# A change to a kernel

A Trainium2 kernel in raw Bass. Each change is traced through the code before it is run; then its result is given, and at the end why.

## The inputs

From the reference program:

~~~python
D_MODEL = 1024
BATCH = 1
SEQ = 256
DEPTH = 2
CHUNK = 64
Q_BLOCK = 128
RMS_EPS = 1e-6
SUBLN_EPS = 1e-5
D_MIX = D_MODEL
D_FF = 4 * D_MODEL
DA_WIDTH = D_MIX // 4
DA_V = 64
DA_HEADS = DA_WIDTH // DA_V
DA_QK = DA_V // 2
MLA_WIDTH = D_MIX // 4
MLA_V = 64
MLA_HEADS = MLA_WIDTH // MLA_V
MLA_NOPE = 64
MLA_ROPE = 32
MLA_Q_LORA = D_MODEL // 4
MLA_KV_LORA = D_MODEL // 8
ROPE_THETA = 10000.0
SSM_WIDTH = D_MIX - DA_WIDTH - MLA_WIDTH
SSM_HEAD_DIM = 64
SSM_HEADS = SSM_WIDTH // SSM_HEAD_DIM
SSM_GROUPS = 2
SSM_STATE = 64
CONV_WIDTH = 4
CONV_CH = SSM_WIDTH + 2 * SSM_GROUPS * SSM_STATE
IN_SIZES = (DA_WIDTH, DA_WIDTH, DA_WIDTH, MLA_Q_LORA, MLA_KV_LORA, MLA_ROPE, SSM_WIDTH, CONV_CH, SSM_HEADS)
D_IN = sum(IN_SIZES)
DEPTH_2 = 1
HEAD_DIM = 64
D_RWKV = D_MODEL // 2
RWKV_HEADS = D_RWKV // HEAD_DIM
DECAY_LORA = 64
ICL_LORA = 64
GATE_LORA = 128
RWKV_GN_EPS = 64e-5
D_MOBA = D_MODEL // 2
MOBA_HEADS = D_MOBA // HEAD_DIM
MOBA_BLOCK = 256
MOBA_TOPK = 3
def setup_inputs(seed=0):
    out = dict(first_inputs(seed))
    for name, value in second_inputs(seed + 1).items():
        if name != "x":
            out[name + "_2"] = value
    return out
def setup_inputs(seed=0):
    import zlib
    import numpy as np
    out = dict(_drawn_inputs(seed))
    spreads = {}
    factors = {'diff_lambda': 4.063,
     'diff_subln_g': 149.075,
     'mla_q_norm_g': 31.306,
     'mla_kv_norm_g': 28.959,
     'conv_b': 3.45,
     'ssm_norm_g': 118.792,
     'rwkv_w2_2': 4.917,
     'rwkv_a0_2': 6.912,
     'rwkv_k_k_2': 4.683,
     'rwkv_k_a_2': 3.62,
     'rwkv_ln_w_2': 4.846,
     'rwkv_ln_b_2': 8.0,
     'ssm_a_re_2': 200.0,
     'ssm_glu_b_2': 22.533,
     'gate_b_2': 4.346,
     'router_group_b_2': 8.0,
     'router_expert_b_2': 20.848,
     'ln2_b_2': 2.735,
     'ssm_a_im_2': 32.008,
     'ssm_b_re_2': 37.88,
     'ssm_b_im_2': 44.027,
     'ssm_c_re_2': 37.696,
     'ssm_c_im_2': 38.648,
     'ssm_log_dt_2': 32.568}
    for name, (base, spread) in spreads.items():
        noise = np.random.default_rng([zlib.crc32(name.encode()), seed]).standard_normal(out[name].shape)
        drawn = base * np.exp(spread * noise) if base else spread * noise
        out[name] = jnp.asarray(drawn.astype(out[name].dtype))
    for name, factor in factors.items():
        out[name] = (out[name] * factor).astype(out[name].dtype)
    return out
~~~

## The kernel

This version passes the check below. Parts that the changes do not touch are left out, as marked.

~~~python
import math
import numpy as np
import concourse.bass as bass
from concourse import mybir
from concourse.alu_op_type import AluOpType as ALU
F32 = mybir.dt.float32
F32R = mybir.dt.float32r
I32 = mybir.dt.int32
ACT = mybir.ActivationFunctionType
AX = mybir.AxisListType.X
MULT, ADD, SUB, MAX, MIN = ALU.mult, ALU.add, ALU.subtract, ALU.max, ALU.min
P = 128
SEQ = 256
# ... lines 14 to 21 left out
TWO_PI = 2 * math.pi
ROUND = 1.5 * 2.0 ** 23
STEP = "step"
class Lane:
    def __init__(self, c, engine, e, sem):
        self.c, self.engine, self.e, self.sem, self.count = c, engine, e, sem, 0
    def mark(self, *name):
        self.count += 1
        if name:
            self.also(*name)
        return self.sem, 1
    def also(self, *name):
        assert name not in self.c.at, name
        self.c.at[name] = self.sem, self.count
    def wait_ge(self, *name):
        while name not in self.c.at:
            yield name
        self.wait_value(*self.c.at[name])
    def wait_own(self):
        self.wait_value(self.sem, self.count)
# ... lines 42 to 49 left out
        of = {"tensor": nc.tensor, "vector": nc.vector, "scalar": nc.scalar, "gpsimd": nc.gpsimd, "sync": nc.sync}
# ... lines 51 to 66 left out
    def take(self, pe, *name):
        i = self.numbers[self.taken % len(self.numbers)]
        self.taken += 1
        if i in self.inside:
            yield from pe.wait_ge("read", *self.inside[i])
        self.inside[i] = name
        self.place[name] = self.c.banks[i]
        return self.c.banks[i]
    def of(self, *name):
        return self.place[name]
# ... lines 77 to 88 left out
    def wait_ge(self, lane, name):
        while name not in self.index:
            yield name
        n = self.index[name]
        lane.wait_value(self.full[n % RING], 16 * (n // RING + 1))
# ... lines 94 to 124 left out
    for _ in range(count):
# ... lines 126 to 139 left out
        self.c, self.at, self.end = c, start, end
    def new(self, name, *shape, dtype=F32):
        n = int(np.prod(shape))
        self.at += -self.at % 8
        where = self.c.arena + 4 * self.at
        self.at += n
        assert self.at <= self.end, (name, self.at, self.end)
        return self.c.nc.alloc_sbuf_tensor_at(name, [P, *shape], dtype, offset=where, align_bytes=32).ap()
    def split(self, name, *shape):
        return self.new(name + "_hi", *shape, dtype=F32R), self.new(name + "_lo", *shape, dtype=F32R)
    def part(self, size=None):
# ... lines 151 to 153 left out
        self.at = start + size
# ... lines 155 to 158 left out
class Core:
    def __init__(self, nc, a):
        self.nc, self.a, self.at, self.stages = nc, a, {}, {}
        self.waited = {engine: {} for engine in ("tensor", "vector", "scalar", "gpsimd", "sync")}
        self.banks = [nc.alloc_psum_tensor(f"bank{i}", [P, 512], F32).ap() for i in range(8)]
        self.ring = WeightRing(self)
        self.x = nc.alloc_sbuf_tensor("x", [P, TT, D], F32).ap()
        self.identity, self.ones, self.head_sum = (nc.alloc_sbuf_tensor(name, [P, P], F32).ap()
# ... lines 167 to 181 left out
def split_rows(pe, bank, xT, w, width=256):
# ... lines 183 to 193 left out
def as_cols(bank):
    return bank.rearrange("p (j s) -> p j s", s=SEQ)
# ... lines 196 to 198 left out
    def of(self, n):
        return tuple(self.pieces[n][0](buffer) for buffer in self.pairs[n % len(self.pairs)])
# ... lines 201 to 235 left out
    for part in (c1, c2, c3):
# ... lines 237 to 239 left out
    dve.e.tensor_scalar(x, x, 3.1415925, -3.1415925, MIN, MAX).then_inc(*dve.mark(*key, "angle"))
# ... lines 241 to 247 left out
    act.e.activation(cos, x, ACT.Sin, scale=0.5).then_inc(*act.mark(*key, "half sine"))
# ... lines 249 to 262 left out
        ins = pool.e.memset(c.freq[:, j:j + 1], float(f))
# ... lines 264 to 277 left out
    c.angle, c.turn = mem.new("angle", TT, 16), mem.new("turn", TT, 16)
# ... lines 279 to 291 left out
        ins = dve.e.tensor_scalar(c.angle[:, t, :], c.freq, c.pos[:, t:t + 1], None, MULT)
    ins.then_inc(*dve.mark())
    yield from sincos_vector(dve, c.rope_cos, c.angle, c.turn, "rope")
def rope(c, dve, out, x, t, heads, scratch):
    cos = c.rope_cos[:, t:t + 1, :].to_broadcast([P, heads, 16])
    sin = c.rope_sin[:, t:t + 1, :].to_broadcast([P, heads, 16])
# ... lines 298 to 343 left out
    bank = yield from c.ada_banks.take(pe, "ada vectors", l)
# ... lines 345 to 347 left out
        part = s.acc[g % 2]
        for _ in range(KT):
            yield STEP
        yield from pe.wait_ge("ada", l, g, KT - 1)
        bank = yield from c.ada_banks.take(pe, "ada columns", l, g)
# ... lines 353 to 371 left out
        for _ in range(KT):
# ... lines 373 to 381 left out
    bank = c.ada_banks.of("ada vectors", l)
# ... lines 383 to 385 left out
        part = s.acc[g % 2]
# ... lines 387 to 401 left out
        bank = c.ada_banks.of("ada columns", l, g)
# ... lines 403 to 420 left out
            dve.e.tensor_tensor(half, c.ada_banks.of("ada gate", l, g, h), half, ADD).then_inc(*dve.mark("read", "ada gate", l, g, h))
# ... lines 422 to 426 left out
        ins = sumsq(dve, small[:, t:t + 1], x[:, t, :], work[:, t, :])
# ... lines 428 to 433 left out
        ins = act.e.activation(work[:, t, :], x[:, t, :], ACT.Copy, scale=small[:, t:t + 1])
# ... lines 435 to 437 left out
        bank = yield from banks.take(pe, *key, k0)
# ... lines 439 to 446 left out
        bank = banks.of(*key, k0)
# ... lines 448 to 456 left out
def modulated_cols_scalar(c, act, banks, hT, pair, scale, shift, *key):
    for k0 in (2, 6):
        yield from act.wait_ge(*key, k0)
        bank = banks.of(*key, k0)
        for k in (k0, k0 + 1):
            ins = act.e.activation(hT[:, k, :], bank[:, (k - k0) * SEQ:(k - k0 + 1) * SEQ], ACT.Identity,
                                   scale=scale[:, k:k + 1], bias=shift[:, k:k + 1])
# ... lines 464 to 507 left out
    for n, (kind, _, width) in enumerate(projection_units(s)):
        yield from pe.wait_ge("in", l, "low", n)
        bank = yield from c.proj_banks.take(pe, "in", l, n)
# ... lines 511 to 515 left out
    bank = yield from c.proj_banks.take(pe, "in", l, "dt")
# ... lines 517 to 523 left out
    for n, (kind, dst, _) in enumerate(units):
# ... lines 525 to 562 left out
        bank, dst = c.out_banks.of(*key, n, t)[:, 0:256], out[:, t, n * 256:(n + 1) * 256]
        ins = lane.e.activation(dst, bank, ACT.Copy) if lane.engine == "scalar" else lane.e.tensor_copy(dst, bank)
# ... lines 565 to 569 left out
        ins = sumsq(dve, small[:, t:t + 1], y[:, t, :], junk)
# ... lines 571 to 591 left out
    bank = yield from c.up_banks.take(pe, "up", l, n)
# ... lines 593 to 612 left out
def mlp_up_scalar(c, s, l, n):
# ... lines 614 to 621 left out
    act.e.activation(s.raw, s.raw, ACT.Square).then_inc(*act.mark("hidden raw", l, n))
# ... lines 623 to 625 left out
    act.e.activation(s.hidden[n % 2][0], s.raw, ACT.Copy).then_inc(*act.mark("hidden high", l, n))
    yield STEP
def mlp_scalar(c, s, l):
# ... lines 629 to 637 left out
    for t in range(TT):
        act.e.activation(s.mlp_work[:, t, 512:1024], c.banks[2 * t + 1], ACT.Copy).then_inc(*act.mark("mlp out", l, t, 1))
def mlp_up_vector(c, s, l, n):
# ... lines 641 to 645 left out
    dve.e.tensor_tensor(lo, s.raw, hi.bitcast(F32), SUB).then_inc(*dve.mark("hidden low", l, n))
# ... lines 647 to 668 left out
        ins = act.e.activation(scores[:, h, 0:keys], scores[:, h, 0:keys], ACT.Exp, bias=negmax[:, h:h + 1],
                               accum_out=total[:, h:h + 1])
    ins.then_inc(*act.mark(*key, "exp"))
def map_transposes_tensor(c, pe, banks, maps, n, t, *key):
    per = 4 // (t + 1)
    for h0 in range(0, n, per):
        bank = yield from banks.take(pe, *key, h0)
# ... lines 676 to 681 left out
    per = 4 // (t + 1)
# ... lines 683 to 688 left out
        ins = lane.e.activation(dst, src, ACT.Copy) if odd else lane.e.tensor_copy(dst, src)
# ... lines 690 to 698 left out
    pe, banks = c.diff.pe, c.diff_banks
# ... lines 700 to 715 left out
        bank = yield from banks.take(pe, "diff out", l, t)
# ... lines 717 to 740 left out
def diff_vector(c, s, l):
    dve, banks, lam, total = c.diff.dve, c.diff_banks, s.lam, s.d_total
# ... lines 743 to 749 left out
    dve.e.scalar_tensor_tensor(lam[:, 4:5], lam[:, 2:3], s.lambda_init, lam[:, 3:4], ADD, SUB).then_inc(*dve.mark())
# ... lines 751 to 782 left out
        dve.e.tensor_copy(yt, banks.of("diff out", l, t)[:, 0:256]).then_inc(*dve.mark("read", "diff out", l, t))
# ... lines 784 to 797 left out
    yield from dve.wait_ge("diff yT", l, 0)
    dve.e.tensor_copy(s.hT[:, 0:2, :], as_cols(banks.of("diff yT", l, 0))).then_inc(*dve.mark("yT", l, "diff"))
# ... lines 800 to 811 left out
    pe, banks = c.latent.pe, c.latent_banks
# ... lines 813 to 817 left out
        bank = yield from banks.take(pe, "latent q", l, t)
# ... lines 819 to 821 left out
        bank = yield from banks.take(pe, "latent kv", l, t)
# ... lines 823 to 851 left out
    bank = yield from banks.take(pe, *key)
# ... lines 853 to 859 left out
def latent_scalar(c, s, l):
# ... lines 861 to 866 left out
    for which, dst in (("q", s.l_qT), ("k", s.l_kT)):
        for h in range(0, 4, 2):
            yield from act.wait_ge("latent T", l, which, h)
            bank = c.latent_banks.of("latent T", l, which, h)
            act.e.activation(dst[0:96, h:h + 2, :], bank[0:96, :].rearrange("p (h s) -> p h s", h=2), ACT.Copy).then_inc(
# ... lines 872 to 879 left out
def latent_vector(c, s, l):
    dve, banks, cq, lora, small, work = c.latent.dve, c.latent_banks, s.vq, s.lora, s.l_small, s.l_work
# ... lines 882 to 889 left out
        ins = dve.e.tensor_scalar(work[:, t, 256:384], lora[:, t, 0:128], small[:, 2 + t:3 + t], None, MULT)
# ... lines 891 to 895 left out
        bank = banks.of("latT", l, k0)
# ... lines 897 to 903 left out
        dve.e.tensor_copy(s.qraw, banks.of("latent q", l, t)[:, 0:384]).then_inc(*dve.mark("read", "latent q", l, t))
# ... lines 905 to 910 left out
        dve.e.tensor_copy(s.kvraw, banks.of("latent kv", l, t)).then_inc(*dve.mark("read", "latent kv", l, t))
# ... lines 912 to 941 left out
    dve.e.tensor_copy(s.hT[:, 2:4, :], as_cols(banks.of("latent out", l))).then_inc(*dve.mark("yT", l, "latent"))
# ... lines 943 to 952 left out
    pe, banks, outs = c.ssm.pe, c.ssm_banks, c.banks[2:4]
# ... lines 954 to 958 left out
    bank = yield from banks.take(pe, "sum col", l)
# ... lines 960 to 966 left out
        bank = yield from banks.take(pe, "bc", l, g)
# ... lines 968 to 973 left out
        bank = yield from banks.take(pe, "xs", l, t)
# ... lines 975 to 992 left out
def state_space_scalar(c, s, l):
    act, banks = c.ssm.act, c.ssm_banks
    for r in range(6):
        yield from act.wait_ge("conv sums", l, r)
        act.e.activation(s.conv[:, r, :], s.conv[:, r, :], ACT.Silu, bias=s.vec[:, V_CONV_B + r:V_CONV_B + r + 1]).then_inc(
# ... lines 998 to 1007 left out
    for t in range(TT):
        yield from act.wait_ge("xs", l, t)
        act.e.activation(s.xs[:, t, :], banks.of("xs", l, t), ACT.Copy).then_inc(*act.mark("xs rows", l, t))
# ... lines 1011 to 1014 left out
        part = s.mix[h % 2]
# ... lines 1016 to 1042 left out
    dve, banks, outs = c.ssm.dve, c.ssm_banks, c.banks[2:4]
# ... lines 1044 to 1086 left out
        part = s.mix[h % 2]
# ... lines 1088 to 1091 left out
            ins = dve.e.tensor_scalar(part[:, t, :], banks.of("sums", l, h)[:, 0:SEQ], s.sum_col[:, t, h:h + 1], 0.0, SUB, MIN)
# ... lines 1093 to 1105 left out
        dve.e.tensor_tensor(out, outs[t], work, ADD).then_inc(*dve.mark("read", "ssm outs", l, t))
# ... lines 1107 to 1146 left out
def first_block_tensor(c):
    ada = modulation_tensor(c, c.layers[0], 0)
    yield from some_steps(ada, KT + 1)
    for l, s in enumerate(c.layers):
# ... lines 1151 to 1157 left out
        yield from c.out.pe.wait_ge("read", "ssm yT", l, 0)
        yield from c.out.pe.wait_ge("read", "ssm yT", l, 2)
# ... lines 1160 to 1175 left out
def first_block_vector(c):
# ... lines 1177 to 1183 left out
    for l, s in enumerate(c.layers):
# ... lines 1185 to 1187 left out
        yield from dve.wait_ge("in scale m", l)
# ... lines 1189 to 1194 left out
        yield from out.wait_ge("ssm yT", l, 0)
        out.e.tensor_copy(s.hT[:, 4:6, :], as_cols(c.row_banks.of("ssm yT", l, 0))).then_inc(*out.mark("read", "ssm yT", l, 0))
# ... lines 1197 to 1201 left out
        yield from c.mlp.dve.wait_ge("in scale f", l)
# ... lines 1203 to 1215 left out
def first_block_scalar(c):
# ... lines 1217 to 1222 left out
    for l, s in enumerate(c.layers):
# ... lines 1224 to 1227 left out
        yield from act.wait_ge("in scale m", l)
# ... lines 1229 to 1234 left out
        yield from out.wait_ge("ssm yT", l, 2)
        out.e.activation(s.hT[:, 6:8, :], as_cols(c.row_banks.of("ssm yT", l, 2)), ACT.Copy).then_inc(*out.mark("read", "ssm yT", l, 2))
# ... lines 1237 to 1254 left out
def first_block_gpsimd(c):
    constants_gpsimd(c)
    for l, s in enumerate(c.layers):
# ... lines 1258 to 1263 left out
    modulation_sync(c, c.start.sp.e, c.layers[0], 0)
C = 32
N_CHUNK = SEQ // C
# ... lines 1267 to 1273 stand in the diff
VECTOR_ROWS_2 = sum(n for _, n in VECTORS_2)
def second_pieces(a):
    w_in = a["w_in_2"].rearrange("a (k p) n -> p (a k) n", p=P)
# ... lines 1277 to 1286 left out
def second_constants_gpsimd(c, s):
    pool = c.join.pool
    for t in range(TT):
        pool.e.iota(s.distance[:, t, :], pattern=[[-1, SEQ]], base=t * P, channel_multiplier=1,
                    allow_small_or_imprecise_dtypes=True).then_inc(*pool.mark())
        select(pool, s.distance[:, t, :], ALU.is_ge, 1e34, t * P, [[-1, SEQ]], 1)
# ... lines 1293 to 1305 left out
    pool.e.memset(s.chunk_start, 1.0).then_inc(*pool.mark())
    pool.wait_own()
    pool.e.memset(s.chunk_start.rearrange("p (n c) -> p n c", c=C)[:, :, 0:1], 0.0).then_inc(*pool.mark())
    pool.e.iota(s.time, pattern=[[1, SEQ]], base=0, channel_multiplier=0,
# ... lines 1310 to 1330 left out
    dve.e.tensor_copy(s.columns, c.row_banks.of("vectors 2")[:, 0:VECTOR_ROWS_2]).then_inc(*dve.mark("read", "vectors 2"))
# ... lines 1332 to 1339 left out
def second_memory(c, s):
    mem = c.mem.part()
    s.distance, s.pair, s.chunk_start = mem.new("distance", TT, SEQ), mem.new("pair_masks", 5, P), mem.new("chunk_start", 4 * SEQ)
    s.time, s.number, s.group_odd = mem.new("time", SEQ), mem.new("number", 1, dtype=I32), mem.new("group_odd", 2)
    s.columns, s.log_dt, s.vector_rows = mem.new("columns", VECTOR_ROWS_2), mem.new("log_dt", 16), mem.new("vector_rows", P)
# ... lines 1345 to 1351 left out
    side = mem.part(SIDE_FLOATS)
# ... lines 1353 to 1368 left out
        ins = lane.e.activation(dst, src, ACT.Copy) if lane.engine == "scalar" else lane.e.tensor_copy(dst, src)
# ... lines 1370 to 1378 left out
    bank = yield from c.row_banks.take(pe, "vectors 2")
# ... lines 1380 to 1385 left out
    for n, (kind, _) in enumerate(input_units(s)):
        yield from pe.wait_ge("in 2", "low", n)
        bank = yield from c.proj_banks.take(pe, "in 2", n)
        product = split_cols if kind == COLS else split_rows
        product(pe, bank, s.x_pair, s.input_weights.of(n)).then_inc(*pe.mark("in 2", "product", n))
def join_scalar(c, s):
# ... lines 1392 to 1395 left out
    for k0 in range(0, KT, 2):
        yield from act.wait_ge("read", "x cols", k0)
        act.e.activation(s.x_pair[0][:, k0:k0 + 2, :], c.hT[:, k0:k0 + 2, :], ACT.Copy).then_inc(*act.mark("x high", k0))
    for n, (kind, dst) in enumerate(units):
# ... lines 1400 to 1402 left out
        bank = c.proj_banks.of("in 2", n)
        src = as_cols(bank) if kind == COLS else bank.rearrange("p (t n) -> p t n", t=TT)
        act.e.activation(dst, src, ACT.Copy).then_inc(*act.mark("read", "in 2", n))
# ... lines 1406 to 1411 left out
        ins = dve.e.tensor_tensor(s.x_pair[1][:, k0:k0 + 2, :], c.hT[:, k0:k0 + 2, :],
                                  s.x_pair[0][:, k0:k0 + 2, :].bitcast(F32), SUB)
# ... lines 1414 to 1437 left out
def add_branch_tensor(c, s, pe, banks, branch, yT):
    yield from pe.wait_ge("branch", branch)
    for half in range(2):
# ... lines 1441 to 1444 left out
        for k in (0, 2):
            bank = yield from banks.take(pe, *name, k)
            product_cols(pe, bank, yT, w[:, :, k * P:(k + 2) * P], 4).then_inc(*pe.mark(*name, k))
# ... lines 1448 to 1482 left out
flat4 = lambda v: v.rearrange("p k s -> p (k s)")
INPUT_STEPS = 13
def head_sums_tensor(c, pe, banks, src, *key):
    yield from pe.wait_ge(*key, "squares")
    for k in range(0, 4, 2):
        bank = yield from banks.take(pe, *key, k)
        pe.e.matmul(bank, c.head_sum, flat4(src[:, k:k + 2, :]), start=True, stop=True).then_inc(*pe.mark(*key, k))
# ... lines 1490 to 1510 left out
def rwkv_input_scalar(c, s):
# ... lines 1512 to 1518 left out
    for k in range(4):
        for which, out, bias in (("decay", s.logw, "rwkv_w0_2"), ("icl", s.icl, "rwkv_a0_2")):
            yield from act.wait_ge("rw", which, k)
            act.e.activation(out[:, k, :], banks.of("rw", which, k)[:, 0:SEQ], ACT.Sigmoid, bias=s.v[bias][:, k:k + 1]).then_inc(
                *act.mark("read", "rw", which, k))
        yield from act.wait_ge("rw", "gate", k)
        act.e.activation(s.rw_gate[:, k, :], banks.of("rw", "gate", k)[:, 0:SEQ], ACT.Copy).then_inc(*act.mark("read", "rw", "gate", k))
# ... lines 1526 to 1531 left out
    for name, src, scale in (("before", s.rw_work, 1.0), ("until", s.run, 1.0), ("inverse", s.run, -1.0)):
        yield from act.wait_ge("rw log", name)
        act.e.activation(s.rw_work, src, ACT.Exp, scale=scale).then_inc(*act.mark("rw exp", name))
# ... lines 1535 to 1537 left out
def rwkv_input_vector(c, s):
# ... lines 1539 to 1541 left out
    for k in range(14):
        dve.wait_own()
        dve.e.tensor_tensor(s.shift_tmp, s.z[:, k, 0:SEQ], s.z[:, k, 1:SEQ + 1], SUB).then_inc(*dve.mark())
# ... lines 1545 to 1549 left out
    for _ in range(4):
        yield STEP
    yield from dve.wait_ge("read", "rw", "icl", 3)
    dve.e.tensor_scalar(s.logw, s.logw, -math.exp(-0.5), None, MULT).then_inc(*dve.mark())
# ... lines 1554 to 1558 left out
    for k in range(0, 4, 2):
        yield from dve.wait_ge("rw kk", k)
        dve.e.tensor_scalar(s.ka[:, k:k + 2, :], as_cols(banks.of("rw kk", k)), 1e-24, None, MAX).then_inc(
# ... lines 1562 to 1577 left out
        ins = dve.e.scalar_tensor_tensor(s.rw_work[:, k, :], s.rw_r[:, k, :], col("rwkv_r_k_2", k), s.rw_k[:, k, :], MULT, MULT)
    ins.then_inc(*dve.mark("rw bonus", "squares"))
    for k in range(0, 4, 2):
        yield from dve.wait_ge("rw bonus", k)
# ... lines 1582 to 1588 stand in the diff
    dve.wait_own()
    dve.e.tensor_tensor(s.rw_work, s.run, s.logw, SUB).then_inc(*dve.mark("rw log", "before"))
    yield STEP
    yield from dve.wait_ge("rw exp", "before")
# ... lines 1593 to 1605 left out
    dve.e.tensor_tensor(chunks(s.rw_work), chunks(s.run)[:, :, C - 1:C].to_broadcast([P, 4 * N_CHUNK, C]), chunks(s.run),
                        SUB).then_inc(*dve.mark("rw log", "end"))
# ... lines 1608 to 1631 left out
def per_head_scalar(act, banks, out, key):
    for h0 in (0, 4):
        yield from act.wait_ge(*key, h0)
        act.e.activation(out[:, h0:h0 + 4, :], four(banks.of(*key, h0)), ACT.Copy).then_inc(*act.mark("read", *key, h0))
# ... lines 1636 to 1752 left out
def scan_scalar(c, s, t):
    act, banks = c.rw.act, c.rw_banks
    key = lambda *name: ("scan", t, *name)
    for n, name in enumerate(SCAN_ROWS):
        if n % 2 == 0:
            yield from act.wait_ge(*key(name))
            act.e.activation(s.rows[name], banks.of(*key(name)).rearrange("p (h e) -> p h e", h=HEADS), ACT.Copy).then_inc(
# ... lines 1760 to 1783 left out
    for n in range(N_HERE):
        yield from act.wait_ge(*key("gain", n))
        act.e.activation(s.G[:, 2 * n:2 * n + 2, 0:P], banks.of(*key("gain", n))[:, 0:256].rearrange("p (a b) -> p a b", b=P),
                         ACT.Copy).then_inc(*act.mark("read", *key("gain", n)))
# ... lines 1788 to 1791 left out
def scan_vector(c, s, t):
# ... lines 1793 to 1820 left out
    dve.e.tensor_tensor(s.N1, s.N1, s.N, SUB).then_inc(*dve.mark("scan", t, "first powers"))
# ... lines 1822 to 1890 left out
def rwkv_output_vector(c, s):
    dve, banks, work, yT = c.rw.dve, c.rw_banks, flat_work(s), s.rw_yT
    col = lambda name, k: s.v[name][:, k:k + 1]
    dve.also("rw mean", "squares")
    for k in range(0, 4, 2):
        yield from dve.wait_ge("rw mean", k)
        dve.wait_own()
        dve.e.scalar_tensor_tensor(yT[:, k:k + 2, :], as_cols(banks.of("rw mean", k)), -1.0 / 64, yT[:, k:k + 2, :], MULT, ADD).then_inc(
# ... lines 1899 to 1901 left out
    dve.e.tensor_tensor(work, yT, yT, MULT).then_inc(*dve.mark("rw var", "squares"))
    for k in range(0, 4, 2):
        yield from dve.wait_ge("rw var", k)
        dve.e.tensor_scalar(work[:, k:k + 2, :], as_cols(banks.of("rw var", k)), 1.0 / 64, 64e-5, MULT, ADD).then_inc(
# ... lines 1906 to 1911 left out
    dve.e.tensor_tensor(yT, yT, work, MULT).then_inc(*dve.mark())
# ... lines 1913 to 1917 left out
    dve.e.tensor_tensor(yT, yT, s.bonus, ADD).then_inc(*dve.mark())
    dve.wait_own()
    dve.e.tensor_tensor(yT, yT, s.rw_gate, MULT).then_inc(*dve.mark("branch", 0))
# ... lines 1921 to 1954 left out
def moba_vector(c, s, h0):
    dve, banks, k = c.side.dve, c.side_banks, h0 // 2
    for t in range(TT):
# ... lines 1958 to 1962 left out
        for e in range(2):
            dve.wait_own()
            for j in range(2):
                h = 2 * (k + j) + e
                ins = dve.e.tensor_scalar(s.mb_scores[:, h - h0, 0:keys], s.distance[:, t, 0:keys], -2.0 ** -(h + 1), None, MULT)
# ... lines 1968 to 1984 left out
    dve.e.tensor_copy(s.mb_yT[:, k:k + 2, :], as_cols(banks.of("mb out", h0))).then_inc(*dve.mark("read", "mb out", h0))
# ... lines 1986 to 1988 left out
def s5_memory(s, mem):
    s.s5_yT, s.u = mem.new("s5_yT", 4, SEQ), mem.new("s5_u", 4, SEQ)
    s.s5_dt, s.mag, s.th, s.s5_turn, s.sn, s.cs = (mem.new(f"s5_{name}", 16) for name in ("dt", "mag", "th", "turn", "sn", "cs"))
    s.lr, s.li, s.den, s.cr, s.ci, s.t1 = (mem.new(f"s5_{name}", 16) for name in ("lr", "li", "den", "cr", "ci", "t1"))
    s.bT, s.cT = ([mem.new(f"s5_{name}{n}", 4, P) for n in range(2)] for name in ("bT", "cT"))
    first, then = mem.part(), mem.part()
    s.b_re, s.b_im, s.c_re, s.c_im = (first.new(f"s5_{name}", *shape) for name, shape in
# ... lines 1996 to 2003 stand in the diff
    pe, banks = c.side.pe, c.side_banks
    for n in range(2):
        name = "s5 u", n
# ... lines 2007 to 2012 left out
def s5_u_scalar(c, s):
    act = c.side.act
    for n in range(2):
# ... lines 2016 to 2025 stand in the diff
    yield STEP
    yield from pe.wait_ge("s5 sides")
    for n, (src, _) in enumerate(s5_transposed(s)):
# ... lines 2029 to 2031 left out
            ins = pe.e.transpose(bank[:, k * P:(k + 1) * P], flat[:, k * P:(k + 1) * P], c.identity)
        ins.then_inc(*pe.mark("s5 T", n))
    yield STEP
# ... lines 2035 to 2057 stand in the diff
        c.ring.next(name, s.pieces["glu"][half])
        yield from c.ring.wait_ge(pe, name)
        w = c.ring.view(name)
        for k in (0, 2):
            bank = yield from banks.take(pe, *name, k)
# ... lines 2063 to 2068 stand in the diff
    for dst, name in ((s.b_re, "ssm_b_re_2"), (s.b_im, "ssm_b_im_2")):
        loads.load(act.e, dst, a[name].rearrange("a (i e) q h -> (a e q) i h", e=2))
    for dst, name in ((s.c_re, "ssm_c_re_2"), (s.c_im, "ssm_c_im_2")):
        loads.load(act.e, dst, a[name].rearrange("a (k g) h q -> (a g h) k q", g=8))
# ... lines 2073 to 2075 left out
    yield from sincos_scalar(act, s.sn, s.cs, s.th, "s5")
    yield STEP
    yield STEP
    for n, (_, dst) in enumerate(s5_transposed(s)):
# ... lines 2080 to 2094 stand in the diff
    act.e.activation(s.s5_yT, s.s5_yT, ACT.Gelu_apprx_tanh).then_inc(*act.mark("s5 gelu"))
    for half in range(2):
        for k in (0, 2):
            yield from act.wait_ge("s5 glu", half, k)
            src = as_cols(banks.of("s5 glu", half, k))
            for j in range(2):
                f = 4 * half + k + j
                ins = act.e.activation(s.glu[half][:, k + j, :], src[:, j, :], ACT.Sigmoid if half else ACT.Identity,
# ... lines 2103 to 2108 stand in the diff
    yield from dve.wait_ge("s5 dt")
    dve.e.tensor_tensor(s.mag, re, s.s5_dt, MULT).then_inc(*dve.mark("s5 log mag"))
    dve.e.tensor_tensor(s.th, im, s.s5_dt, MULT).then_inc(*dve.mark())
    yield from sincos_vector(dve, s.cs, s.th, s.s5_turn, "s5")
# ... lines 2113 to 2116 left out
    for out, x, y, op in ((s.lr, s.mag, s.cs, MULT), (s.li, s.mag, s.sn, MULT), (s.den, re, re, MULT), (s.t1, im, im, MULT)):
# ... lines 2118 to 2124 left out
    for out, x, y, op in ((s.cr, s.lr, re, MULT), (s.t1, s.li, im, MULT), (s.cr, s.cr, s.t1, ADD), (s.cr, s.cr, s.den, MULT),
                          (s.ci, s.li, re, MULT), (s.t1, s.lr, im, MULT), (s.ci, s.ci, s.t1, SUB), (s.ci, s.ci, s.den, MULT)):
# ... lines 2127 to 2130 left out
    for e in range(2):
        hs, n = slice(64 * e, 64 * e + 64), slice(16 * e, 16 * e + 16)
        crb, cib = (v[hs, :].unsqueeze(2).to_broadcast([64, 16, 16]) for v in (s.cr, s.ci))
        bre, bim, t2 = s.b_re[hs, :, :], s.b_im[hs, :, :], s.t2[hs, :, :]
        for out, x, y, op in ((s.bb[0][hs, :, n], crb, bre, MULT), (t2, cib, bim, MULT),
                              (s.bb[0][hs, :, n], s.bb[0][hs, :, n], t2, SUB), (s.bb[1][hs, :, n], crb, bim, MULT),
                              (t2, cib, bre, MULT), (s.bb[1][hs, :, n], s.bb[1][hs, :, n], t2, ADD)):
            dve.wait_own()
            dve.e.tensor_tensor(out, x, y, op).then_inc(*dve.mark())
    for dst, src, sign in ((s.cc[0], s.c_re, 1.0), (s.cc[1], s.c_im, -1.0)):
        for e in range(2):
# ... lines 2142 to 2176 stand in the diff
            for src, dst in ((br, gr), (bi, gi)):
                ins = dve.e.tensor_tensor_scan(dst[:, j, :], keep, src[:, j, :], 0.0, MULT, ADD)
        ins.then_inc(*dve.mark())
        yield STEP
        dve.wait_own()
# ... lines 2182 to 2197 stand in the diff
        for k in (0, 2):
            yield from dve.wait_ge("read", "s5 glu", half, k)
    dve.e.tensor_tensor(yT, s.glu[0], s.glu[1], MULT).then_inc(*dve.mark("branch", 2))
def rwkv_branch_tensor(c, s):
# ... lines 2202 to 2218 left out
def side_branches_tensor(c, s):
    pe, banks = c.side.pe, c.side_banks
# ... lines 2221 to 2223 left out
    yield from meet(c, "tensor", "moba", "side")
# ... lines 2225 to 2227 left out
    yield from add_branch_tensor(c, s, pe, banks, 2, s.s5_yT)
def side_branches_scalar(c, s):
    act, banks = c.side.act, c.side_banks
# ... lines 2231 to 2234 left out
    yield from meet(c, "scalar", "moba", "side")
# ... lines 2236 to 2241 left out
def side_branches_vector(c, s):
    dve, banks = c.side.dve, c.side_banks
# ... lines 2244 to 2310 left out
def layer_norm_vector(dve, out, x, w, b, small, junk, *key):
    for t in range(TT):
# ... lines 2313 to 2317 left out
        dve.e.tensor_scalar(x[:, t, :], x[:, t, :], small[:, t:t + 1], None, SUB).then_inc(*dve.mark())
# ... lines 2319 to 2375 left out
def route_scalar(c, s):
    act, banks = c.tail.act, c.row_banks
    for t in range(TT):
        yield from act.wait_ge("ln1", "out", t)
        act.e.activation(s.x_rows[0][:, t, :].rearrange("p (k q) -> p k q", k=KT), c.x[:, t, :].rearrange("p (q k) -> p k q", k=KT),
                         ACT.Copy).then_inc(*act.mark("x rows high", t))
# ... lines 2382 to 2386 left out
    for k in range(KT):
        yield from act.wait_ge("gather", k)
        act.e.activation(s.x_sorted[0][:, k, :, :], four(banks.of("gather", k)), ACT.Copy).then_inc(*act.mark("sorted high", k))
    for b0 in range(0, BLOCKS, 2):
        yield from act.wait_ge("slot T", b0)
        act.e.activation(s.slot_T[:, b0:b0 + 2, :], as_cols(banks.of("slot T", b0)), ACT.Copy).then_inc(*act.mark("read", "slot T", b0))
# ... lines 2393 to 2403 left out
def route_vector(c, s):
# ... lines 2405 to 2415 left out
    dve.e.tensor_tensor(s.exps, g, wide(s.top, 4), SUB).then_inc(*dve.mark("group logits"))
# ... lines 2417 to 2439 left out
    dve.e.tensor_tensor(s.second, s.second, s.top, SUB).then_inc(*dve.mark("second logits"))
# ... lines 2441 to 2464 left out
    for k in range(KT):
        yield from dve.wait_ge("sorted high", k)
        dve.e.tensor_tensor(s.x_sorted[1][:, k, :, :], four(banks.of("gather", k)), s.x_sorted[0][:, k, :, :].bitcast(F32),
                            SUB).then_inc(*dve.mark("read", "gather", k))
    dve.also("x sorted")
def places_vector(c, s):
# ... lines 2471 to 2475 left out
    dve.e.tensor_tensor_scan(s.ends, c.ones[:, 0:32], s.counts, 0.0, MULT, ADD).then_inc(*dve.mark())
    dve.wait_own()
    dve.e.tensor_tensor(s.starts, s.ends, s.counts, SUB).then_inc(*dve.mark())
# ... lines 2479 to 2498 left out
    dve.e.tensor_tensor(s.across, s.across, s.past, SUB).then_inc(*dve.mark())
# ... lines 2500 to 2508 left out
    for b in range(BLOCKS):
        ins = dve.e.tensor_scalar(s.here[:, b, :], s.counts, float(b), None, ALU.is_equal)
        dve.e.tensor_scalar(s.own[:, b, :], s.starts, s.slot_index[:, b:b + 1], None, ALU.is_le).then_inc(*dve.mark())
        dve.wait_own()
        dve.e.scalar_tensor_tensor(s.own[:, b, :], s.ends, s.slot_index[:, b:b + 1], s.own[:, b, :], ALU.is_gt, MULT).then_inc(*dve.mark())
def slot_weights_vector(c, s):
# ... lines 2515 to 2523 left out
    dve.e.tensor_tensor(s.slot_w, s.slot_w, s.here, SUB).then_inc(*dve.mark())
# ... lines 2525 to 2563 left out
def expert_high(c, s, n):
# ... lines 2565 to 2569 left out
    for i, kind in enumerate(("gate", "up")):
        wait_raw(s, act, kind, n)
        act.e.activation(pair[0][:, :, i * D_EXPERT:(i + 1) * D_EXPERT], expert_raw(s, kind, n), ACT.Copy).then_inc(
            *act.mark("expert", "high", kind, n))
def expert_low(c, s, n):
    dve, pair = c.moe.dve, s.e_pair[n % 2]
    for i, kind in enumerate(("gate", "up")):
        yield from dve.wait_ge("expert", "high", kind, n)
        part = slice(i * D_EXPERT, (i + 1) * D_EXPERT)
        dve.e.tensor_tensor(pair[1][:, :, part], expert_raw(s, kind, n), pair[0][:, :, part].bitcast(F32), SUB).then_inc(
            *dve.mark("expert", "low", kind, n))
        dve.also("expert", "used", kind, n)
def experts_tensor(c, s):
    pe, inner, turned, outs = c.moe.pe, c.banks[0:2], c.banks[2:4], c.banks[4:8]
    for b0 in range(0, BLOCKS, 2):
        yield from pe.wait_ge("read", "slot T", b0)
    for n in range(-1, PAIRS):
        if n >= 0:
# ... lines 2588 to 2592 left out
            ins.then_inc(*pe.mark("expert", "turned", n))
# ... lines 2594 to 2638 left out
def experts_scalar(c, s):
# ... lines 2640 to 2644 left out
    for n in range(-1, PAIRS):
# ... lines 2646 to 2652 left out
        if n >= 0:
            yield from act.wait_ge("expert", "turned", n)
            act.e.activation(s.e_hT[n % 2], c.banks[2 + n % 2][:, 0:2 * P], ACT.Copy).then_inc(*act.mark("expert", "hidden T", n))
# ... lines 2656 to 2661 left out
    for b in range(BLOCKS):
        yield from act.wait_ge("y sorted")
        act.e.activation(s.y_pair[0][:, b, :], s.y_sorted[:, b, :], ACT.Copy).then_inc(*act.mark("y high", b))
# ... lines 2665 to 2672 left out
def experts_vector(c, s):
# ... lines 2674 to 2678 left out
    for n in range(-1, PAIRS):
        if n >= 0:
            yield from dve.wait_ge("expert", "silu", n)
            if n >= 2:
                yield from dve.wait_ge("expert", "turned", n - 2)
# ... lines 2684 to 2692 left out
    for b in range(BLOCKS):
        yield from dve.wait_ge("y high", b)
        dve.e.tensor_tensor(s.y_pair[1][:, b, :], s.y_sorted[:, b, :], s.y_pair[0][:, b, :].bitcast(F32), SUB).then_inc(*dve.mark("y low", b))
# ... lines 2696 to 2726 left out
def second_block_vector(c, s):
# ... lines 2728 to 2746 left out
    for t in range(TT):
        for half in range(2):
            part = slice(half * 512, (half + 1) * 512)
# ... lines 2750 to 2752 left out
def make_stages(c):
# ... lines 2754 to 2759 left out
    c.rw, c.side = Stage(c, "rw", "tensor vector scalar"), Stage(c, "side", "tensor vector scalar")
# ... lines 2761 to 2773 left out
    yield from first_block_scalar(c)
    yield from second_block_scalar(c, s)
def gpsimd_program(c, s):
    yield from first_block_gpsimd(c)
# ... lines 2778 to 2783 stand in the diff
    sp = c.start.sp
    first_block_sync(c)
    yield from c.ring.loads(sp)
# ... lines 2787 to 2811 left out
INPUTS = [
# ... lines 2813 to 2817 left out
    'ssm_d_2', 'ssm_log_dt_2', 'ssm_glu_w_2', 'ssm_glu_b_2', 'w_up_rwkv_2', 'w_up_moba_2', 'w_up_ssm_2',
# ... lines 2819 to 2838 left out
~~~

## The check

Each version is built for the chip and then run in the instruction-level simulator with its race detector on. The run must end, and the outputs must be finite and agree with the reference within bounds. A version can fail by a data race, a semaphore race, a deadlock, NaN or inf, wrong values, a read of memory that it has not written, or a refusal by the build. The simulator fills memory that was never written with NaN and refuses most reads of bytes that still belong to an earlier tile.

## Change 1, to the kernel above

~~~diff
--- before.py
+++ after.py
@@ -1267,7 +1267,7 @@
 OFF_MOBA, OFF_SSM, OFF_GATE = 1792, 3328, 3840
 HEADS = 8
 ALPHA = 2.0 ** 0.25
-SIDE_FLOATS = 9400
+SIDE_FLOATS = 9408
 VECTORS_2 = [("rwkv_mu_2", 14), ("rwkv_w0_2", 4), ("rwkv_a0_2", 4), ("rwkv_k_k_2", 4), ("rwkv_k_a_2", 4),
              ("rwkv_r_k_2", 4), ("rwkv_ln_w_2", 4), ("rwkv_ln_b_2", 4), ("ssm_d_2", 4), ("ssm_glu_b_2", 8),
              ("gate_b_2", 24), ("ssm_a_re_2", 16), ("ssm_a_im_2", 16)]
@@ -1582,7 +1582,7 @@
         dve.e.tensor_tensor(s.bonus[:, k:k + 2, :], as_cols(banks.of("rw bonus", k)), s.v_cols[:, k:k + 2, :], MULT).then_inc(
             *dve.mark("read", "rw bonus", k))
     yield STEP
-    dve.e.tensor_tensor_scan(flat4(s.run), s.chunk_start, flat4(s.logw), 0.0, MULT, ADD).then_inc(*dve.mark())
+    dve.e.tensor_tensor_scan(flat4(s.run), s.chunk_start, flat4(s.logw), 0.0, MULT, ADD).then_inc(*dve.mark("rw run"))
     part = lambda n: s.AR[:, :, :, n * P:(n + 1) * P].rearrange("p k t s -> p (k t) s")
     tiled = lambda v: v.rearrange("p k (t s) -> p (k t) s", t=TT)
     chunks = lambda v: v.rearrange("p k (n c) -> p (k n) c", c=C)
@@ -1996,8 +1996,10 @@
                                       (("b_re", (16, 16)), ("b_im", (16, 16)), ("c_re", (4, 64)), ("c_im", (4, 64))))
     s.bb, s.t2 = [first.new(f"s5_bb{n}", 16, 32) for n in range(2)], first.new("s5_t2", 16, 16)
     s.cc = [first.new(f"s5_cc{n}", 4, P) for n in range(2)]
-    s.s5_cos, s.s5_sin, s.s5_turns, s.s5_angle, s.br, s.bi, s.gr, s.gi = (
-        then.new(f"s5_{name}", 2, SEQ) for name in ("cos", "sin", "turns", "angle", "br", "bi", "gr", "gi"))
+    s.turned = [[then.new(f"s5_{name}{n}", 2, SEQ) for name in ("br", "bi", "gr", "gi")] for n in range(2)]
+    own = [then.new(f"s5_{name}0", 2, SEQ) for name in ("sin", "cos")]
+    s.sincos = [own, [s.chunk_start[:, n * 2 * SEQ:(n + 1) * 2 * SEQ].rearrange("p (j s) -> p j s", j=2) for n in range(2)]]
+    s.s5_angle = s.distance
     s.glu = [mem.new(f"s5_glu{n}", 4, SEQ) for n in range(2)]
     s.s5_gates, s.s5_tmp = mem.new("s5_gates", 8, SEQ), mem.new("s5_tmp", 2, SEQ)
 def s5_u_tensor(c, s):
@@ -2016,10 +2018,28 @@
         yield from act.wait_ge("s5 u", n)
         act.e.activation(s.u[:, 2 * n:2 * n + 2, :], as_cols(c.side_banks.of("s5 u", n)), ACT.Copy).then_inc(*act.mark("read", "s5 u", n))
         yield STEP
+def s5_angles_gpsimd(c, s):
+    pool = c.start.pool
+    for part in range(8):
+        sin, _ = s.sincos[part % 2]
+        yield from pool.wait_ge("s5 cycles", part)
+        if part >= 2:
+            yield from pool.wait_ge("s5 h", part - 2)
+        pool.e.tensor_scalar(sin, s.s5_angle, ROUND, -ROUND, ADD, ADD).then_inc(*pool.mark())
+        pool.wait_own()
+        pool.e.tensor_tensor(s.s5_angle, s.s5_angle, sin, SUB).then_inc(*pool.mark("s5 angle", part))
 def s5_transposed(s):
     return (s.bb[0], s.bT[0]), (s.bb[1], s.bT[1]), (s.cc[0], s.cT[0]), (s.cc[1], s.cT[1])
 def s5_part(part):
     return part // 2, 2 * part, 64 * (part % 2)
+def s5_in_tensor(s, pe, banks, part):
+    k, i0, r0 = s5_part(part)
+    for side in range(2):
+        bank = yield from banks.take(pe, "s5 in", part, side)
+        for j in range(2):
+            ch = slice(r0 + 32 * j, r0 + 32 * j + 32)
+            ins = pe.e.matmul(bank[:, j * SEQ:(j + 1) * SEQ], s.bT[side][ch, k, :], s.u[ch, k, :], start=True, stop=True)
+        ins.then_inc(*pe.mark("s5 in", part, side))
 def s5_tensor(c, s):
     pe, banks = c.side.pe, c.side_banks
     yield STEP
@@ -2035,23 +2055,23 @@
     for n in range(4):
         yield from pe.wait_ge("read", "s5 T", n)
     yield from pe.wait_ge("read", "s5 u", 1)
+    yield STEP
+    yield from s5_in_tensor(s, pe, banks, 0)
     for part in range(8):
+        yield STEP
+        if part + 1 < 8:
+            yield from s5_in_tensor(s, pe, banks, part + 1)
+        yield STEP
         k, i0, r0 = s5_part(part)
-        yield STEP
-        for j in range(2):
-            ch = slice(r0 + 32 * j, r0 + 32 * j + 32)
-            bank = yield from banks.take(pe, "s5 in", part, j)
-            pe.e.matmul(bank[:, 0:SEQ], s.bT[0][ch, k, :], s.u[ch, k, :], start=True, stop=True)
-            pe.e.matmul(bank[:, SEQ:2 * SEQ], s.bT[1][ch, k, :], s.u[ch, k, :], start=True, stop=True).then_inc(*pe.mark("s5 in", part, j))
-        yield STEP
-        yield STEP
+        br, bi, gr, gi = s.turned[part % 2]
         yield from pe.wait_ge("s5 h", part)
         bank = yield from banks.take(pe, "s5 out", part)
         for j in range(2):
             ch = slice(r0 + 32 * j, r0 + 32 * j + 32)
-            pe.e.matmul(bank[ch, 0:SEQ], s.cT[0][:, k, ch], s.br[:, j, :], start=True, stop=False)
-            ins = pe.e.matmul(bank[ch, 0:SEQ], s.cT[1][:, k, ch], s.bi[:, j, :], start=False, stop=True)
+            for n, (side, h) in enumerate(((0, br), (1, bi), (0, gr), (1, gi))):
+                ins = pe.e.matmul(bank[ch, 0:SEQ], s.cT[side][:, k, ch], h[:, j, :], start=n == 0, stop=n == 3)
         ins.then_inc(*pe.mark("s5 out", part))
+        yield STEP
     yield from pe.wait_ge("s5 gelu")
     for half in range(2):
         name = "s5 glu", half
@@ -2063,6 +2083,22 @@
             product_cols(pe, bank, s.s5_yT, w[:, :, k * P:(k + 2) * P], 4).then_inc(*pe.mark(*name, k))
         pe.also("used", *name)
         yield STEP
+def s5_angles_scalar(s, act, part):
+    i0 = s5_part(part)[1]
+    if part:
+        yield from act.wait_ge("s5 turn", part - 1)
+    for j in range(2):
+        ins = act.e.activation(s.s5_angle[:, j, :], s.time, ACT.Copy, scale=s.th[:, i0 + j:i0 + j + 1])
+    ins.then_inc(*act.mark("s5 cycles", part))
+def s5_sincos_scalar(c, s, act, part):
+    sin, cos = s.sincos[part % 2]
+    yield from act.wait_ge("s5 angle", part)
+    act.e.activation(sin, s.s5_angle, ACT.Sin, scale=6.283185)
+    act.e.activation(cos, s.s5_angle, ACT.Sin, scale=3.1415925).then_inc(*act.mark())
+    act.wait_own()
+    act.e.activation(cos, cos, ACT.Square).then_inc(*act.mark())
+    act.wait_own()
+    act.e.activation(cos, cos, ACT.Identity, scale=-2.0, bias=c.ones[:, 0:1]).then_inc(*act.mark("s5 turn", part))
 def s5_scalar(c, s):
     a, act, banks = c.a, c.side.act, c.side_banks
     loads = Loads(c, "s5", 4)
@@ -2080,15 +2116,14 @@
         yield from act.wait_ge("s5 T", n)
         act.e.activation(dst, four(banks.of("s5 T", n)), ACT.Copy).then_inc(*act.mark("read", "s5 T", n))
     yield STEP
+    yield from act.wait_ge("s5 cycles")
+    yield from act.wait_ge("rw run")
+    yield from s5_angles_scalar(s, act, 0)
     for part in range(8):
-        yield from act.wait_ge("s5 angle", part)
-        act.e.activation(s.s5_sin, s.s5_angle, ACT.Sin, scale=6.283185)
-        act.e.activation(s.s5_cos, s.s5_angle, ACT.Sin, scale=3.1415925).then_inc(*act.mark())
-        act.wait_own()
-        act.e.activation(s.s5_cos, s.s5_cos, ACT.Square).then_inc(*act.mark())
-        act.wait_own()
-        act.e.activation(s.s5_cos, s.s5_cos, ACT.Identity, scale=-2.0, bias=c.ones[:, 0:1]).then_inc(*act.mark("s5 turn", part))
-        yield STEP
+        yield from s5_sincos_scalar(c, s, act, part)
+        yield STEP
+        if part + 1 < 8:
+            yield from s5_angles_scalar(s, act, part + 1)
         yield STEP
         yield STEP
     yield from act.wait_ge("s5 y", 7)
@@ -2103,6 +2138,13 @@
                                        bias=s.v["ssm_glu_b_2"][:, f:f + 1])
             ins.then_inc(*act.mark("read", "s5 glu", half, k))
         yield STEP
+def s5_y_vector(s, dve, banks, part):
+    k, _, r0 = s5_part(part)
+    ch = slice(r0, r0 + 64)
+    yield from dve.wait_ge("s5 out", part)
+    dve.e.scalar_tensor_tensor(s.s5_yT[ch, k, :], s.u[ch, k, :], s.v["ssm_d_2"][ch, k:k + 1], banks.of("s5 out", part)[ch, 0:SEQ],
+                               MULT, ADD).then_inc(*dve.mark("read", "s5 out", part))
+    dve.also("s5 y", part)
 def s5_vector(c, s):
     dve, banks, u, yT = c.side.dve, c.side_banks, s.u, s.s5_yT
     re, im = s.v["ssm_a_re_2"], s.v["ssm_a_im_2"]
@@ -2142,35 +2184,29 @@
             ins = dve.e.tensor_scalar(dst[:, :, 64 * e:64 * e + 64], src, s.group_odd[:, e:e + 1], sign, MULT, MULT)
     ins.then_inc(*dve.mark("s5 sides"))
     yield STEP
-    dve.e.tensor_scalar(s.th, s.th, 1 / TWO_PI, None, MULT).then_inc(*dve.mark())
+    dve.e.tensor_scalar(s.th, s.th, 1 / TWO_PI, None, MULT).then_inc(*dve.mark("s5 cycles"))
     yield STEP
     for n in range(4):
         yield from dve.wait_ge("read", "s5 T", n)
-    cos, sin, turns, angle, br, bi, gr, gi = s.s5_cos, s.s5_sin, s.s5_turns, s.s5_angle, s.br, s.bi, s.gr, s.gi
     for part in range(8):
         k, i0, r0 = s5_part(part)
-        ch = slice(r0, r0 + 64)
-        dve.wait_own()
-        for j in range(2):
-            ins = dve.e.tensor_scalar(angle[:, j, :], s.time, s.th[:, i0 + j:i0 + j + 1], None, MULT)
-        ins.then_inc(*dve.mark())
-        dve.wait_own()
-        dve.e.tensor_scalar(turns, angle, ROUND, -ROUND, ADD, ADD).then_inc(*dve.mark())
-        dve.wait_own()
-        dve.e.tensor_tensor(angle, angle, turns, SUB).then_inc(*dve.mark("s5 angle", part))
-        yield STEP
+        br, bi, gr, gi = s.turned[part % 2]
+        sin, cos = s.sincos[part % 2]
         yield from dve.wait_ge("s5 turn", part)
-        for j in range(2):
-            yield from dve.wait_ge("s5 in", part, j)
-            bank = banks.of("s5 in", part, j)
-            dve.e.tensor_tensor(br[:, j, :], bank[:, 0:SEQ], cos[:, j, :], MULT)
-            dve.e.tensor_tensor(gi[:, j, :], bank[:, 0:SEQ], sin[:, j, :], MULT)
-            dve.e.tensor_tensor(bi[:, j, :], bank[:, SEQ:2 * SEQ], cos[:, j, :], MULT)
-            dve.e.tensor_tensor(gr[:, j, :], bank[:, SEQ:2 * SEQ], sin[:, j, :], MULT).then_inc(*dve.mark("read", "s5 in", part, j))
+        yield from dve.wait_ge("s5 in", part, 0)
+        re = as_cols(banks.of("s5 in", part, 0))
+        dve.e.tensor_tensor(br, re, cos, MULT)
+        dve.e.tensor_tensor(gi, re, sin, MULT).then_inc(*dve.mark("read", "s5 in", part, 0))
+        yield from dve.wait_ge("s5 in", part, 1)
+        im = as_cols(banks.of("s5 in", part, 1))
+        dve.e.tensor_tensor(bi, im, cos, MULT)
+        dve.e.tensor_tensor(gr, im, sin, MULT).then_inc(*dve.mark("read", "s5 in", part, 1))
         dve.wait_own()
         dve.e.tensor_tensor(br, br, gr, ADD)
         dve.e.tensor_tensor(bi, bi, gi, SUB).then_inc(*dve.mark())
         yield STEP
+        if part:
+            yield from s5_y_vector(s, dve, banks, part - 1)
         dve.wait_own()
         for j in range(2):
             keep = s.mag[:, i0 + j:i0 + j + 1].to_broadcast([P, SEQ])
@@ -2182,16 +2218,11 @@
         dve.e.tensor_tensor(br, cos, gr, MULT)
         dve.e.tensor_tensor(bi, sin, gr, MULT).then_inc(*dve.mark())
         dve.wait_own()
-        dve.e.tensor_tensor(gr, sin, gi, MULT).then_inc(*dve.mark())
-        dve.wait_own()
-        dve.e.tensor_tensor(gi, cos, gi, MULT)
-        dve.e.tensor_tensor(br, br, gr, SUB).then_inc(*dve.mark())
-        dve.wait_own()
-        dve.e.tensor_tensor(bi, bi, gi, ADD).then_inc(*dve.mark("s5 h", part))
-        yield from dve.wait_ge("s5 out", part)
-        dve.e.scalar_tensor_tensor(yT[ch, k, :], u[ch, k, :], s.v["ssm_d_2"][ch, k:k + 1], banks.of("s5 out", part)[ch, 0:SEQ],
-                                   MULT, ADD).then_inc(*dve.mark("read", "s5 out", part))
-        dve.also("s5 y", part)
+        dve.e.scalar_tensor_tensor(gr, sin, -1.0, gi, MULT, MULT).then_inc(*dve.mark())
+        dve.wait_own()
+        dve.e.tensor_tensor(gi, cos, gi, MULT).then_inc(*dve.mark("s5 h", part))
+        yield STEP
+    yield from s5_y_vector(s, dve, banks, 7)
     for half in range(2):
         yield STEP
     for half in range(2):
@@ -2778,6 +2809,7 @@
     yield from meet(c, "gpsimd", DEPTH - 1, "mlp")
     second_constants_gpsimd(c, s)
     c.join.pool.also("over", "join", "second", "gpsimd")
+    yield from s5_angles_gpsimd(c, s)
     yield from meet(c, "gpsimd", "second", *BRANCHES)
     yield from route_constants_gpsimd(c, s)
 def sync_program(c, s, out):
~~~

### Trace

1. The hunks, in order.
- `SIDE_FLOATS` goes from 9400 to 9408.
- The rwkv scan's bare mark becomes "rw run".
- `s5_memory`: `s.turned` has two sets of four [2, 256] buffers. `s.sincos[0]` is new space, `s.sincos[1]` is the two halves of `s.chunk_start`, and `s.s5_angle` is `s.distance`.
- New `s5_angles_gpsimd` does the rounding and subtraction on the pool.
- New `s5_in_tensor` uses one bank per side (re, im), with both `j` in it. `s5_tensor` issues part+1 early and accumulates four products in "s5 out".
- New `s5_angles_scalar` and `s5_sincos_scalar`; `s5_scalar` gains waits on "s5 cycles" and "rw run".
- New `s5_y_vector`, delayed by one part. `s5_vector` drops the angle work and the final sum and difference.
- `gpsimd_program` calls the pool generator before the branches' meeting.

2. Space. `s5_yT` and `u` take 2048 floats, the twelve 16-float vectors 192, and `bT`, `cT` 2048: 4288. `then` holds 8·512 + 2·512 = 5120, and 4288 + 5120 = 9408, exactly the new constant. `first` holds 1024 + 1024 + 256 + 1024 = 3328. The arena grows by 32 bytes; its total is left out.

3. Does `then` trample `first`? Pool writes `sin` of part 0 at float 4096 of `then`, past the 3328 of `first`. The vector engine writes `br` of part 0 after `dve.wait_ge("read", "s5 T", n)` for all four n, so the transposes' inputs are dead. `glu` is allocated over the same region; scalar writes it only after "s5 gelu", which follows "s5 y" 7, which follows "s5 out" 7. That ordering covers every PE read of `turned`.

4. Are `distance` and `chunk_start` free when overwritten? Scalar's first write to `s5_angle` follows "s5 cycles", a mark of the side vector lane. The printed `moba_vector` reads of `distance` are on that lane, and tensor and scalar meet "moba" and "side" between their MoBA and S5 work; the vector's own ordering is left out. For `chunk_start`, the printed reader is the scan now marked "rw run". Scalar waits on it before "s5 cycles" 0, and pool first writes `sincos[1]` after "s5 cycles" 1. That is transitively ordered.

5. Could "rw run" on the scalar queue deadlock? `wait_ge` yields until the name is in `c.at`, so the wait is emitted only after the scan and all that the scan waited for have been emitted. Such a wait is never on a later-emitted instruction. The remaining question is whether the generators stall.

6. Generator chain. Part 0: scalar marks cycles 0, pool marks angle 0, scalar marks turn 0. Vector reads "s5 in" 0 and marks h 0; PE then marks out 0. Part 2: pool needs "s5 h" 0, already marked. Part 7: pool needs h 5. The last `s5_y_vector` needs out 7, which needs h 7. The bank order is in 0, in 1, out 0, in 2, out 1. Even with only two banks, out 0 takes the bank of in(1,0), which vector reads in part 1 before it waits for out 0. No circular need appears.

7. Buffer reuse, middle trip, part 2. Vector writes `turned[0]` after its part 1 waited "s5 out" 0, so PE's reads are finished. Pool overwrites `sin0` after h 0, whose mark sits on `gi = cos * gi`, behind every sin and cos read. Scalar overwrites `cos0` after angle 2, which follows that pool wait. Scalar writes `angle` of part p+1 after "s5 turn" p, which covers both of its Sin reads and pool's work.

8. Arithmetic. After the scans, `br = cos*gr`, `bi = sin*gr`, then `gr = (sin * -1.0) * gi`, then `gi = cos*gi`, with `wait_own` between conflicting writes. PE sums cT0·br + cT1·bi + cT0·gr + cT1·gi, giving cT0·(cos gr − sin gi) + cT1·(sin gr + cos gi), the old value. Flags are start on n = 0 and stop on n = 3. The two `j` groups write 32 different output partitions, thus separate quadrants.

9. Engine legality. Pool's two operations touch only SBUF. `s.time` scaled by the [P, 1] slice of `s.th` gives cycles per time step as before. Vector takes one PSUM input per operation: `re` or `im` with SBUF cos or sin.

10. Now the input products:
`ch = slice(r0 + 32 * j, r0 + 32 * j + 32)`
`pe.e.matmul(bank[:, j * SEQ:(j + 1) * SEQ], s.bT[side][ch, k, :], s.u[ch, k, :], start=True, stop=True)`
Part 0, side 0: j = 0 contracts partitions 0–31 and writes columns 0–255 of all 128 partitions. j = 1 contracts partitions 32–63 and writes columns 256–511 of the same bank. The second `start` clears bits, not data, so nothing is lost there.

11. Do the two run one after another? The operands start at partitions 0 and 32, so they are row tiles 0 and 1. The Trainium skill's TensorE page says row tiles of different row groups run concurrently, starting about 4 ns apart. Its PSUM page says that different row tiles may not access one PSUM bank at the same time, that software must synchronise them, and that such writes into one bank × quadrant raise a collision. Nothing stands between these two matmuls: no wait, no semaphore, only the queue.

12. The removed code took `bank = yield from banks.take(pe, "s5 in", part, j)`. Each bank received both sides from one `ch`, one row tile, and the other row tile went to the other bank. The change swaps this grouping. Part 1 has rows 64–95 and 96–127, part 7 the same with k = 3: 16 pairs in all, on every schedule. Columns 0–255 and 256–511 are disjoint, but both halves lie in the same 2 KiB bank and all four quadrants, so disjoint columns do not help.

13. Weighing. Reuse of `distance`, `chunk_start`, `turned` and the sin/cos pairs is ordered by the printed waits, space comes out exact, and the algebra holds. The unguarded place is `s5_in_tensor`, where row tiles 0 and 1 (or 2 and 3) write one bank back to back. It would be met at part 0, before any value reaches an output. The forecast is a PSUM bank conflict; the doubt is whether the detector follows row tiles within one engine.

Verdict before the run: it fails with a data race (chance of passing: 32 in 100).

### Result

The version failed with a data race.

~~~text
PsumBankConflict: PSUM bank conflict (core 0): PE WRITE(bank6) and the earlier PE WRITE(bank6) both use PSUM bank 6, partitions 0-31, and nothing orders them: the earlier instruction is PE instruction #4906 and engine PE is only synchronized with PE instructions through #4897. PSUM collision: two Tensor Engine matmuls from different row tiles (stationary operands at SBUF partitions 0 and 32, tiling mode 32x128) write the same PSUM bank quadrant (partitions 0-127 and 0-127) without ordering. The PE array runs different row tiles of one tiling mode concurrently; on trn2 this is NRT error 1004 (PSUM_COLLISION) at 4 or more fp32 columns per matmul and silently wrong sums at 1-2 columns.
Prior Instruction I-9341 :  PE Matmult out=[dt.float32@bank6_set:[[512, 128], [1, 256]]] in=[dt.float32@s5_u_366_set:[[1024, 32], [1, 256]], dt.float32@s5_bT0_379_set:[[512, 32], [1, 128]]] start_tensor_calc=True stop_tensor_calc=True tile_size=(32, 128) tile_position=(0, 0) 
Current Instruction I-9342 :  PE Matmult out=[dt.float32@bank6_set+256:[[512, 128], [1, 256]]] in=[dt.float32@s5_u_366_set+32768:[[1024, 32], [1, 256]], dt.float32@s5_bT0_379_set+16384:[[512, 32], [1, 128]]] start_tensor_calc=True stop_tensor_calc=True tile_size=(32, 128) tile_position=(32, 0)  update:S[side_tensor]++1
~~~

## Trying a fix

Steps 10 to 12 found this: I-9341 and I-9342 are `s5_in_tensor`'s j = 0 and j = 1 matmuls of part 0, side 0, at tile positions (0, 0) and (32, 0), both in bank6. A completion wait between them must order the row tiles while keeping one bank per side.

~~~diff
--- before.py
+++ after.py
@@ -2039,4 +2039,7 @@
         for j in range(2):
             ch = slice(r0 + 32 * j, r0 + 32 * j + 32)
+            if j:
+                ins.then_inc(*pe.mark())
+                pe.wait_own()
             ins = pe.e.matmul(bank[:, j * SEQ:(j + 1) * SEQ], s.bT[side][ch, k, :], s.u[ch, k, :], start=True, stop=True)
         ins.then_inc(*pe.mark("s5 in", part, side))
~~~

The first matmul now increments the side tensor semaphore and the second waits for that count, so all 16 pairs are ordered. The increment sits on the matmul itself, and its target was already issued, so the wait adds no circular need. Later marks shift consistently by 16 in all. The "s5 out" products contract all 128 rows and differ only in column tile. A hidden fault in pool lane use or the left-out meetings remains the main risk. Chance of passing: 83 in 100.

The patched version passed the check.

The run confirms that the completion wait orders the pairs and that no other fault shows; the patched version was not run on a chip. The patch cures the fault and keeps one bank per side with the merged vector operations. It gives up the overlap of the two row tiles within each of the 16 pairs, and later PE instructions queue behind each wait. No other printed line shows the slip.

## Why change 1 failed

The deciding rule is on the Trainium skill's PSUM page and in the message: queue order does not separate two row tiles of one tiling mode that write one bank quadrant, and disjoint columns do not help.

What protected these lines before the change was `take(pe, "s5 in", part, j)`: each bank held both sides of one row tile.

A chip would be harmed: each matmul writes 256 columns, and the message and the page give error 1004 at 4 or more.

The trace in hindsight. Steps 10 to 12 decided it, and they hold. Recounted: 4288 + 5120 = 9408 floats, `first` is 3328, and 8 parts times 2 sides gives 16 pairs, of which the run reports only the first. The result settles step 13's doubt, "whether the detector follows row tiles within one engine": it does. Step 4 rested partly on left-out lines for `distance`, and step 3's placing of `first`, `then` and `glu` depends on the partly unprinted body of `part`. The patched version keeps those buffers and passed in the simulator.

To carry over. When a change regroups matmuls over PSUM banks, list the start partition of each stationary operand: two different row tiles of one tiling mode writing one bank quadrant need a completion wait or an explicit drain between them, or separate banks, even on one queue and in disjoint columns.
